# A change to a kernel

A Trainium2 kernel in raw Bass. Each change is traced through the code before it is run; then its result is given, and at the end why.

## The inputs

From the reference program:

~~~python
D_MODEL = 1024
BATCH = 1
SEQ = 512
DEPTH = 1
H_A = 8
DQK_A = D_MODEL // 16
DV_A = D_MODEL // 8
QK_A = H_A * DQK_A
V_A = H_A * DV_A
CHUNK = 64
CONV_K = 4
H_B = 8
HD_B = D_MODEL // 8
W_B = H_B * HD_B
QBLK = 128
D_FF = 4 * D_MODEL
EPS = 1e-6
IN_SIZES = (QK_A, QK_A, V_A, V_A, H_A, H_A, W_B, W_B, W_B, D_MODEL, D_MODEL)
IN_COLS = sum(IN_SIZES)
N_MIXERS = 2
RMS_EPS = 1e-6
GN_EPS = 1e-6
NEG_INF = -1e30
NSA_HEADS = 16
NSA_HEAD_DIM = 64
NSA_KV_GROUPS = 4
NSA_Q_PER_GROUP = NSA_HEADS // NSA_KV_GROUPS
NSA_WIDTH = NSA_HEADS * NSA_HEAD_DIM
NSA_KV_WIDTH = NSA_KV_GROUPS * NSA_HEAD_DIM
CMP_BLOCK = 32
CMP_STRIDE = 16
CMP_HIDDEN = 256
SLC_BLOCK = 64
SLC_TOPN = 16
SLC_Q_BLOCK = 32
WIN_SIZE = 512
WIN_Q_BLOCK = 128
FORCED_SCORE = 1e3
NSA_PROJ = NSA_WIDTH + 6 * NSA_KV_WIDTH + 3 * NSA_HEADS + 3 * NSA_WIDTH
REL_BUCKETS = 32
REL_MAX_DIST = 128
RET_HEADS = 4
RET_QK_DIM = 256
RET_V_DIM = 512
RET_QK_WIDTH = RET_HEADS * RET_QK_DIM
RET_CHUNK = 128
def setup_inputs(seed=0):
    out = dict(first_inputs(seed))
    for name, value in second_inputs(seed + 1).items():
        if name != "x":
            out[name + "_2"] = value
    return out
def setup_inputs(seed=0):
    import zlib
    import numpy as np
    out = dict(_drawn_inputs(seed))
    spreads = {}
    factors = {'b_gate': 8.0, 'sb_q_norm_g': 3.121, 'sb_k_norm_g': 2.911, 'nsa_cmp_k_pos_2': 2.681}
    for name, (base, spread) in spreads.items():
        noise = np.random.default_rng([zlib.crc32(name.encode()), seed]).standard_normal(out[name].shape)
        drawn = base * np.exp(spread * noise) if base else spread * noise
        out[name] = __import__('jax').numpy.asarray(drawn.astype(out[name].dtype))
    for name, factor in factors.items():
        out[name] = (out[name] * factor).astype(out[name].dtype)
    return out
~~~

## The kernel

This version passes the check below. Parts that the changes do not touch are left out, as marked.

~~~python
from contextlib import ExitStack
import numpy as np
import concourse.bass as bass
from concourse import mybir
ALU = mybir.AluOpType
ACT = mybir.ActivationFunctionType
AX_X = mybir.AxisListType.X
F32 = mybir.dt.float32
F32R = mybir.dt.float32r
P = 128
S = 512
D = 1024
TB = S // P
KT = D // P
SLAB = 256
EPS = 1e-6
HA = 8
DQK = 64
HB = 8
HD = 128
DFF = 4 * D
HN = 16
DH = 64
GN = 4
NCMP = 31
CSTRIDE = 16
CLEN = 32
BUCKETS = 32
NEG = -1e30
QA, KA, VA, OA, IF = 0, 512, 1024, 2048, 3072
QB, KB, VB, GA, GB = 3088, 4112, 5136, 6160, 7184
NQ, NKC, NVC, NKS, NVS, NKW, NVW, NG, NZ = 0, 1024, 1280, 1536, 1792, 2048, 2304, 2560, 2608
CAUSAL_AT = (0, 512, 1024, 896)
CAUSAL_W = (512, 384, 256, 128)
CAUSAL = 1280
ROWS_AT = (896, 1024, 512, 0)
ROWS_W = (128, 256, 384, 512)
V_MIX, V_MLP, V_PRE, V_MNORM, V_CONV, V_BGATE, V_POSK, V_POSV, V_QN, V_KN, V_ROWS = (
    0, 8, 16, 24, 32, 64, 80, 96, 112, 113, 114)
C_ID, C_TRI, C_NEG, C_MIN, C_STRIP, C_VALID, C_ALL = 0, 128, 256, 384, 512, 592, 596
REV = S + P
OH_REV, OH_W = 1024, 1024 + REV
VEC_PARTS = (("mix_g", (V_MIX, 8)), ("mlp_g", (V_MLP, 8)), ("pre_g", (V_PRE, 8)),
             ("mnorm_g", (V_MNORM, 8)), ("conv_w", (V_CONV, 32)), ("b_gate", (V_BGATE, 16)),
             ("pos_k", (V_POSK, 16)), ("pos_v", (V_POSV, 16)), ("qn_g", (V_QN, 1)), ("kn_g", (V_KN, 1)))
ACT_VECS = 5
def constants():
    j = np.arange(P)[:, None]
    s = np.arange(P)[None, :]
    c = np.zeros((P, C_ALL), np.float32)
    c[:, C_ID:C_ID + P] = j == s
    c[:, C_TRI:C_TRI + P] = np.where(j >= s, -1.0, 0.0)
    c[:, C_NEG:C_NEG + P] = -1.0
    c[:, C_MIN:C_MIN + P] = np.where(j < s, -NEG, NEG)
    c[:, C_STRIP + 39] = 1.0
    t = np.arange(TB)[None, :] * P + j
    c[:, C_VALID:C_VALID + TB] = t >= CLEN - 1
    return c
def bucket_table():
    dist = np.concatenate([np.arange(OH_REV) - 511, 511 - np.arange(OH_W - OH_REV)])
    n = np.maximum(dist, 0)
    half = BUCKETS // 2
    large = half + (np.log(np.maximum(n, 1) / half) / np.log(128 / half) * half + 1e-9).astype(int)
    bucket = np.where(n < half, n, np.minimum(large, BUCKETS - 1))
    t = (bucket[None, :] == np.arange(BUCKETS)[:, None]) & (dist >= 0)[None, :]
    return np.concatenate([t, (dist < 0)[None, :]]).astype(np.float32)
class Order:
    def __init__(self, eng, sem):
        self.eng, self.sem, self.n, self.shift = eng, sem, 0, 0
    def link(self, ins):
        ins.then_inc(self.sem, 1)
        self.n += 1
        self.eng.wait_ge(self.sem, self.n + self.shift)
def program(nc, a, out):
    with ExitStack() as ctx:
        def sem(name):
            return ctx.enter_context(nc.semaphore(name))
        base = -(-nc.sbuf_base // 64) * 64
        top = [base]
        def sb(name, shape, dt=F32, at=None):
            size = int(np.prod(shape[1:])) * 4
            if at is None:
                at = top[0]
                top[0] += -(-size // 32) * 32
                assert top[0] <= nc.sbuf_usable_end, (name, top[0])
            return nc.alloc_sbuf_tensor_at(name, shape, dt, offset=at)
# ... lines 87 to 92 left out
        arena = top[0]
        K16 = 16384
# ... lines 95 to 121 left out
        qn = sb("qn", [P, 8, S], at=arena)
# ... lines 123 to 133 left out
        cmp_in = [sb("cmp_in_k", [P, 16, GN * NCMP], at=arena + 5 * K16),
                  sb("cmp_in_v", [P, 16, GN * NCMP], at=arena + 4 * K16)]
        cbias = sb("cbias", [P, TB, NCMP, HN], at=arena + 4 * K16 + 8192)
        clog = [sb(f"clog{i}", [P, HN, NCMP], at=arena + 3 * K16 + 8192 * i) for i in range(2)]
        cpt = sb("cpt", [NCMP, HN, P], at=arena + 4 * K16)
        probs = [sb(f"probs{i}", [P, CAUSAL], at=arena + 5 * K16 + 5120 * i) for i in range(2)]
        probs_t = sb("probs_t", [P, CAUSAL], at=arena + 5 * K16 + 10240)
        y2 = sb("y2", [P, TB, D], at=arena)
# ... lines 142 to 158 left out
        table = sb("table", [BUCKETS + 1, HN])
        w2k = sb("w2k", [P, 2, DH], at=arena + 5 * K16 + 8192)
        w2v = sb("w2v", [P, 2, DH], at=arena + 5 * K16 + 8704)
        hid = sb("hid", [P, 2, GN * NCMP], at=arena + 5 * K16 + 9216)
        onehot = sb("onehot", [BUCKETS + 1, OH_W], at=t1 + 4096)
        bias_rev_sb = sb("bias_rev_sb", [HN, 640], at=t1 + 4096 + 4 * OH_W)
        bias_fwd_sb = sb("bias_fwd_sb", [P, 8, HN], at=t1 + 4096 + 4 * OH_W + 2560)
        gq_s = sb("gq_s", [P, 1])
        mn_q = sb("mn_q", [P, HA])
        half_bg = sb("half_bg", [P, HA])
        kc = sb("kc", [P, 2, NCMP])
        vc = sb("vc", [NCMP, GN, DH])
        cmax = sb("cmax", [P, HN])
        csum = sb("csum", [P, 2, HN])
        rmax = sb("rmax", [P, 2, TB])
# ... lines 174 to 176 left out
        ps_g = ctx.enter_context(nc.psum_tensor("ps_g", [P, 2, 512], F32))
        ps_z = ctx.enter_context(nc.psum_tensor("ps_z", [P, 1536], F32))
        ps_t = ctx.enter_context(nc.psum_tensor("ps_t", [P, 1536], F32))
        ident = cst[:, C_ID:C_ID + P]
        def col(v, k):
            return vec[:, v + k:v + k + 1]
        def row_picker(i, rows_):
            at = C_STRIP + 39 - i
            return cst[:, at:at + rows_]
        def spread(i, k, m=P):
            return cst[0:k, C_ID + i:C_ID + i + 1].broadcast_to([k, m])
# ... lines 188 to 212 left out
        gates_ready = sem("gates_ready")
# ... lines 214 to 252 left out
        cmp_ready = sem("cmp_ready")
        hid_mm = sem("hid_mm")
        hid_ready = sem("hid_ready")
        kvc_mm = sem("kvc_mm")
        kvc_ready = sem("kvc_ready")
        cb_mm = sem("cb_mm")
        cb_ready = sem("cb_ready")
        c_scores = sem("c_scores")
        c_log = sem("c_log")
        c_exp = sem("c_exp")
        c_t = sem("c_t")
        c_tc = sem("c_tc")
        c_pv = sem("c_pv")
# ... lines 266 to 279 left out
        W, NW = a["w_in"], a["nsa_w_in"]
        slabs = []
        def add(kind, mat, col0, n, row0=0, w=SLAB):
            first = len(slabs)
            for i in range(n):
                slabs.append((mat, row0, col0 + i * w, w, kind, i))
            return first
        N_QA = add("conv", W, QA, 4)
        N_IF = add("if", W, IF, 1, w=P)
        N_VA = add("va", W, VA, 4)
        N_QB = add("qb", W, QB, 8)
        N_VB = add("vb", W, VB, 4)
        N_OA = add("oa", W, OA, 4)
        N_GA = add("ga", W, GA, 4)
        N_GB = add("gb", W, GB, 4)
        N_WO = add("wo", a["w_out"], 0, 4)
        N_MLP = len(slabs)
# ... lines 297 to 299 left out
        N_NQ = add("nq", NW, NQ, 4)
        N_KC = add("nkc", NW, NKC, 1)
        N_VC = add("nvc", NW, NVC, 1)
        N_NG = add("ng", NW, NG, 1, w=P)
        N_KS = add("nks", NW, NKS, 1)
        N_KW = add("nkw", NW, NKW, 1)
        N_VS = add("nvs", NW, NVS, 1)
        N_VW = add("nvw", NW, NVW, 1)
        N_NZ = add("nz", NW, NZ, 12)
        N_NO = add("no", a["nsa_w_out"], 0, 4)
        N_ALL = len(slabs)
        MLP_SLABS = 8
        SB_CUT = 4
        FEATURE = {"conv", "if", "ng", "qb", "oa", "ga", "gb", "up", "nq", "nkc", "nvc", "nks", "nkw"}
        BY_ACT = {"norm": 1, "conv": 1, "no": 1, "oa": 1, "ga": 1, "gb": 2, "up": 2, "nz": 1}
        BY_DVE = {"gb": 1, "up": 1}
        norm_before = {N_QA, N_MLP, N_NQ, N_NO}
        tile_of, norm_tile_of, kinds = {}, {}, []
        def tiles_of(n):
            return slabs[n][3] // P if slabs[n][4] in FEATURE else TB
# ... lines 320 to 330 left out
        MLP_TILES = tile_of[N_MLP + MLP_SLABS] - tile_of[N_MLP]
        CMP_TILES = (((N_VS, 2),), ((N_VS, 3), (N_VW, 0)), ((N_VW, 1),), ((N_VW, 2), (N_VW, 3)))
        def end_tile(n):
            return tile_of[n] + tiles_of(n)
        def wait_tile_free(eng, t, r=0):
            eng.wait_ge(tile_free[t % 2], t // 2 + 1 + MLP_TILES // 2 * r)
        def split_hi(act, n, r=0):
            if n >= N_ALL:
                return
            b, w = n % 2, slabs[n][3]
            extra = n >= N_IF and b == N_IF % 2
            act.wait_ge(raw_landed[b], 16 * (n // 2 + 1 + extra) + 16 * (MLP_SLABS // 2) * r)
            if n >= 2:
                act.wait_ge(tile_ready, tile_of[n - 1] + MLP_TILES * r)
            nc.scalar.activation(w_hi[b][:, :, 0:w], w_raw[b][:, :, 0:w], ACT.Copy).then_inc(hi_done, 1)
        def split_lo(dve, n, r=0):
            if n >= N_ALL:
                return
            b, w = n % 2, slabs[n][3]
            dve.wait_ge(hi_done, n + 1 + MLP_SLABS * r)
            nc.vector.tensor_tensor(w_lo[b][:, :, 0:w], w_raw[b][:, :, 0:w],
                                    w_hi[b][:, :, 0:w].bitcast(F32), ALU.subtract).then_inc(lo_done, 1)
        def mm_tile(pe, n, i, first_tile=None, hi=act_hi, lo=act_lo, r=0, ks=range(KT),
                    activation_ready=None):
            t, kind = tile_of[n] + i, slabs[n][4]
            b, w = n % 2, slabs[n][3]
            pe.wait_ge(lo_done, n + 1 + MLP_SLABS * r)
            wait_tile_free(pe, t - 2, r)
            m = slice(i * P, (i + 1) * P)
            for k in ks:
                if activation_ready is not None and i == 0:
                    activation_ready(k)
                if first_tile is not None and i == 0 and (t - first_tile - k) % 2:
                    wait_tile_free(pe, first_tile + k, r)
                if kind in FEATURE:
                    o = ps_g[:, t % 2, :]
                    three = ((w_hi[b][:, k, m], hi[:, k, :]), (w_hi[b][:, k, m], lo[:, k, :]),
                             (w_lo[b][:, k, m], hi[:, k, :]))
                else:
                    o = ps_g[:, t % 2, 0:w]
                    three = ((hi[:, k, m], w_hi[b][:, k, 0:w]), (hi[:, k, m], w_lo[b][:, k, 0:w]),
                             (lo[:, k, m], w_hi[b][:, k, 0:w]))
                for j, (stationary, moving) in enumerate(three):
                    mm = nc.tensor.matmul(o, stationary, moving, start=(k == 0 and j == 0),
                                          stop=(k == KT - 1 and j == 2))
            if ks[-1] == KT - 1:
                mm.then_inc(tile_ready, 1)
        def mm_slab(pe, n, first_tile=None, hi=act_hi, lo=act_lo, r=0, activation_ready=None):
            for i in range(tiles_of(n)):
                mm_tile(pe, n, i, first_tile, hi, lo, r, activation_ready=activation_ready)
        def feature_bank(n, k):
            if k < 2:
                return ps_g[:, (norm_tile_of[n] + k) % 2, :]
            k -= 2
            return (ps_z, ps_t)[k // 3][:, k % 3 * 512:(k % 3 + 1) * 512]
        def feature_tiles(pe, n, src, scaled, block_ready, between=None):
            t0 = norm_tile_of[n]
            def turn(b, ks):
                for k in ks:
                    moving = diag[:, b, :] if scaled else ident
                    mm = nc.tensor.matmul(feature_bank(n, k)[:, b * P:(b + 1) * P],
                                          src[:, b, k * P:(k + 1) * P], moving, start=True, stop=True)
                    if b == TB - 1:
                        mm.then_inc(tile_ready if k < 2 else norm_done, 1)
# ... lines 395 to 405 left out
            turn(TB - 1, range(KT))
        def features_ready(pe, n, which):
            def wait(k):
                if k >= 2:
                    pe.wait_ge(norm_lo, 6 * which + k - 1)
                elif k == 1:
                    wait_tile_free(pe, norm_tile_of[n] + 1)
            return wait
        def tile_done(eng, t, r=0):
            eng.wait_ge(tile_ready, t + 1 + MLP_TILES * r)
        def after_act(eng, t, k, r=0):
            eng.wait_ge(ev_act, act_count[t] + k + ACT_ROUND * r)
        def after_dve(eng, t, k, r=0):
            eng.wait_ge(ev_dve, dve_count[t] + k + DVE_ROUND * r)
        m0, m1 = tile_of[N_MLP], tile_of[N_MLP + MLP_SLABS]
        ACT_ROUND = act_count[m1] - act_count[m0]
        DVE_ROUND = dve_count[m1] - dve_count[m0]
        def act_feature_tile(act, n, k, which, gain):
            if k < 2:
                tile_done(act, norm_tile_of[n] + k)
            else:
                act.wait_ge(norm_done, 6 * which + k - 1)
            scale = 1.0 if gain is None else col(gain, k)
            nc.scalar.activation(act_hi[:, k, :], feature_bank(n, k), ACT.Copy,
                                 scale=scale).then_inc(ev_act if k < 2 else norm_hi, 1)
        def dve_feature_tile(dve, n, k, which, gain):
            t = norm_tile_of[n] + k
            if k < 2:
                after_act(dve, t, 1)
            else:
                dve.wait_ge(norm_hi, 6 * which + k - 1)
            src, hi = feature_bank(n, k), act_hi[:, k, :].bitcast(F32)
            if gain is None:
                ins = nc.vector.tensor_tensor(act_lo[:, k, :], src, hi, ALU.subtract)
            else:
                ins = nc.vector.scalar_tensor_tensor(act_lo[:, k, :], src, col(gain, k), hi, ALU.mult,
                                                     ALU.subtract)
            ins.then_inc(tile_free[t % 2] if k < 2 else norm_lo, 1)
        def act_evacuate(act, n, i, r=0):
            kind, s = slabs[n][4], slabs[n][5]
            t = tile_of[n] + i
            g, free = t % 2, tile_free[t % 2]
            f = 2 * s + i
            cols = slice(s * SLAB, (s + 1) * SLAB)
            if kind == "conv":
                wait_tile_free(act, t)
                nc.scalar.activation(qk_a[:, f, :], conv_t[:, g, :], ACT.Silu).then_inc(ev_act, 1)
                return
            if kind in ("if", "wo", "down"):
                return
            tile_done(act, t, r)
            if kind in ("va", "vb"):
                dst = v_a if kind == "va" else v_b
                nc.scalar.copy(dst[:, i, cols], ps_g[:, g, 0:SLAB]).then_inc(free, 1)
            elif kind == "qb":
                dst = q_b[:, f, :] if f < HB else k_b[:, f - HB, :]
                nc.scalar.copy(dst, ps_g[:, g, :]).then_inc(free, 1)
            elif kind in ("oa", "ga"):
                bias = 0.0 if kind == "oa" else half_bg[:, f:f + 1]
                nc.scalar.activation(ev_t[:, g, :], ps_g[:, g, :], ACT.Tanh, bias=bias,
                                     scale=0.5).then_inc(ev_act, 1)
            elif kind == "gb":
                nc.scalar.activation(ev_t[:, g, :], ps_g[:, g, :], ACT.Sigmoid,
                                     bias=col(V_BGATE, 8 + f)).then_inc(ev_act, 1)
                after_dve(act, t, 1)
                nc.scalar.copy(y_hi[:, f, :], ev_t[:, g, :]).then_inc(ev_act, 1)
            elif kind == "up":
                nc.scalar.activation(ev_t[:, g, :], ps_g[:, g, :], ACT.Relu).then_inc(ev_act, 1)
                after_dve(act, t, 1, r)
                nc.scalar.copy(up_hi[:, f, :], relu_t[:, g, :]).then_inc(ev_act, 1)
            elif kind == "nq":
                half = f // 2 % 2
                for e in range(2):
                    dst = qn[64 * half:64 * half + 64, 4 * (f // 4) + (2 * f + e) % 4, :]
                    ins = nc.scalar.mul(dst, ps_g[64 * e:64 * e + 64, g, :], DH ** -0.5)
                ins.then_inc(free, 1)
            elif kind in ("nkc", "nvc"):
                pair = pairk if kind == "nkc" else pairv
                for e in range(2):
                    src = ps_g[64 * e:64 * e + 64, g, :]
                    nc.scalar.copy(pair[0:64, 2 * i + e, :], src)
                    ins = nc.scalar.copy(pair[64:128, 2 * i + e, 0:S - 1], src[:, 1:S])
                ins.then_inc(free, 1)
            elif kind in ("nks", "nkw"):
                dst = ks if kind == "nks" else kw
                nc.scalar.copy(dst[:, i, :], ps_g[:, g, :]).then_inc(free, 1)
            elif kind in ("nvs", "nvw"):
                dst = vs if kind == "nvs" else vw
                nc.scalar.copy(dst[:, i, :], ps_g[:, g, 0:SLAB]).then_inc(free, 1)
            elif kind == "ng":
                nc.scalar.activation(gate_f[:], ps_g[0:48, g, :], ACT.Tanh, scale=0.5).then_inc(free, 1)
            elif kind == "no":
                nc.scalar.activation(ev_t[:, g, 0:SLAB], ps_g[:, g, 0:SLAB], ACT.Square,
                                     accum_out=ssq_y[:, i, s:s + 1]).then_inc(ev_act, 1)
            elif kind == "nz":
                nc.scalar.activation(ev_t[:, g, 0:SLAB], ps_g[:, g, 0:SLAB], ACT.Tanh,
                                     scale=0.5).then_inc(ev_act, 1)
        def dve_evacuate(dve, order, n, i, r=0):
# ... lines 504 to 566 left out
        NORM_PARTS = ((0, TB - 1), (TB - 1, TB))
        def act_rms(act, which, block_there):
            for p, (b0, b1) in enumerate(NORM_PARTS):
                for b in range(b0, b1):
                    block_there(b)
                    ins = nc.scalar.activation(squares[b][:], x_sb[:, b, :], ACT.Square,
                                               accum_out=ssq[:, which, b:b + 1])
                ins.then_inc(sq_done, 1)
                act.wait_ge(var_ready, 2 * which + p + 1)
                nc.scalar.activation(rstd[:, which, b0:b1], ssq[:, which, b0:b1],
                                     ACT.Sqrt).then_inc(std_ready, 1)
        def dve_rms(dve, order, which):
            for p, (b0, b1) in enumerate(NORM_PARTS):
                dve.wait_ge(sq_done, 2 * which + p + 1)
                v = ssq[:, which, b0:b1]
                nc.vector.tensor_scalar(v, v, 1.0 / D, EPS, ALU.mult, ALU.add).then_inc(var_ready, 1)
                dve.wait_ge(std_ready, 2 * which + p + 1)
                r = rstd[:, which, b0:b1]
                order.link(nc.vector.reciprocal(r, r))
                for b in range(b0, b1):
                    nc.vector.tensor_scalar(diag[:, b, :], ident, rstd[:, which, b:b + 1], None,
                                            ALU.mult).then_inc(diag_ready, 1)
        block = ctx.enter_context(nc.Block())
        @block.sync
        def _(sp):
            def load_slab(n):
                mat, row0, col0, w, _, _ = slabs[n]
                if n >= 2:
                    sp.wait_ge(lo_done, n - 1)
                parts = ((0, 0, 32), (32, HA, w - 32)) if n == N_IF else ((0, 0, w),)
                for at, skip, m in parts:
                    src = mat[row0:row0 + D, col0 + skip:col0 + skip + m]
                    sp.dma_start(w_raw[n % 2][:, :, at:at + m], src.rearrange("(k p) n -> p k n", p=P))\
                        .then_inc(raw_landed[n % 2], 16)
# ... lines 601 to 609 left out
            with sp.Fori(0, 4) as r:
                for j in range(MLP_SLABS):
# ... lines 612 to 615 left out
                    else:
                        src = down_rows[:, bass.ds(r, 1), :, (j - 4) * SLAB:(j - 3) * SLAB]
                        src = src.rearrange("p q k n -> p (q k) n")
                    sp.dma_start(w_raw[n % 2][:], src).then_inc(raw_landed[n % 2], 16)
            for n in range(N_NQ, N_ALL):
                if n == N_KC:
# ... lines 622 to 638 left out
        def _(pe):
            def turn_vectors():
                pe.wait_ge(vec_in, 16 * ACT_VECS)
                pe.wait_ge(vec_in_pool, 16 * (len(VEC_PARTS) - ACT_VECS + 2))
                nc.tensor.transpose(ps_g[:, 0, 0:V_ROWS], vec_rows[:], ident[0:V_ROWS, 0:V_ROWS])\
                    .then_inc(vec_t, 1)
                pe.wait_ge(vec_ready, 1)
            feature_tiles(pe, N_QA, x_sb, True, lambda b: pe.wait_ge(diag_ready, b + 1), turn_vectors)
            for n in range(N_QA, N_QA + 4):
                mm_slab(pe, n, activation_ready=features_ready(pe, n, 0) if n == N_QA else None)
# ... lines 649 to 670 left out
            for h in range(HA):
# ... lines 672 to 696 left out
                nc.tensor.matmul(ps_t[0:40, 1024:1024 + P], row_picker(h, 40), decay[:, 0:P],
                                 start=(h == 0), stop=False, skip_group_check=True).then_inc(a_pv, 1)
                mm_tile(pe, n, 1)
                pe.wait_ge(a_den, h + 1)
# ... lines 701 to 706 left out
            for j in range(16):
# ... lines 708 to 715 left out
                if j >= 8:
# ... lines 717 to 719 left out
                    for i in (2 * (j - 8), 2 * (j - 8) + 1):
# ... lines 721 to 723 left out
                        nc.tensor.matmul(ps_z[:, at:at + 512], spread(i, 16), stat_row[:],
                                         start=True, stop=True).then_inc(b_bc, 1)
                    h = j - 8
                    if h >= 2:
                        pe.wait_ge(a_y, h - 1)
                    nc.tensor.matmul(ps_t[:, 512 * (h % 2):512 * (h % 2) + 512], spread(h, HA),
                                     rows[2][:], start=True, stop=True).then_inc(a_bc, 1)
            def sb_values(h):
                pe.wait_ge(b_attn, h + 1)
# ... lines 733 to 778 left out
            for n in range(N_WO, N_WO + 4):
                mm_slab(pe, n, tile_of[N_GB] if n == N_WO else None, y_hi, y_lo)
            feature_tiles(pe, N_MLP, x_sb, True, lambda b: pe.wait_ge(diag_ready, TB + b + 1))
            with pe.Fori(0, 4) as r:
                for j in range(4):
                    mm_slab(pe, N_MLP + j, r=r,
                            activation_ready=features_ready(pe, N_MLP, 1) if j == 0 else None)
                for j in range(4, MLP_SLABS):
                    mm_slab(pe, N_MLP + j, tile_of[N_MLP] if j == 4 else None, up_hi, up_lo, r=r)
            feature_tiles(pe, N_NQ, x_sb, True, lambda b: pe.wait_ge(diag_ready, 2 * TB + b + 1))
            for n in range(N_NQ, N_KS + 1):
                mm_slab(pe, n, activation_ready=features_ready(pe, n, 2) if n == N_NQ else None)
            def compress(which, w1):
                pe.wait_ge(cmp_ready, which + 1)
                if which == 0:
                    pe.wait_ge(w1_in, 64)
# ... lines 795 to 798 left out
                for m in range(2):
                    for k in range(16):
                        mm = nc.tensor.matmul(ps_t[:, m * 512:m * 512 + GN * NCMP],
                                              w1[:, k, m * P:(m + 1) * P], cmp_in[which][:, k, :],
                                              start=(k == 0), stop=(k == 15))
                mm.then_inc(hid_mm, 1)
            compress(0, w1k)
            wait_tile_free(pe, tile_of[N_NG])
# ... lines 807 to 812 left out
            for g in range(GN):
                half = 64 * (g % 2)
                for m in range(2):
                    mm = nc.tensor.matmul(ps_z[half:half + 64, g // 2 * NCMP:(g // 2 + 1) * NCMP],
                                          w2k[:, m, :], hid[:, m, g * NCMP:(g + 1) * NCMP],
                                          start=(m == 0), stop=(m == 1))
            mm.then_inc(kvc_mm, 1)
            compress(1, w1v)
            mm_tile(pe, N_KW, 1)
            def cmp_scores(b):
                if b == 0:
                    pe.wait_ge(kvc_ready, 1)
                    wait_tile_free(pe, end_tile(N_NQ + 3) - 1)
                    wait_tile_free(pe, end_tile(N_NQ + 3) - 2)
                else:
                    pe.wait_ge(c_log, b)
                for h in range(HN):
                    g, half = h // 4, 64 * (h // 4 % 2)
                    at = 512 * (g % 2) + (4 * (g // 2) + h % 4) * NCMP
                    mm = nc.tensor.matmul(ps_z[:, at:at + NCMP],
                                          qn[half:half + 64, 4 * (g // 2) + h % 4, b * P:(b + 1) * P],
                                          kc[half:half + 64, g // 2, :], start=True, stop=True)
                mm.then_inc(c_scores, 1)
            def cmp_transposes(b):
                pe.wait_ge(c_exp, b + 1)
                for q in range(4):
                    if 4 * b + q >= 2:
                        pe.wait_ge(c_tc, 4 * b + q - 1)
                    for h in range(4):
                        mm = nc.tensor.transpose(
                            ps_t[0:NCMP, 512 * (q % 2) + h * P:512 * (q % 2) + (h + 1) * P],
                            clog[b % 2][:, 4 * q + h, :], ident)
                    mm.then_inc(c_t, 1)
            def cmp_values(b):
                pe.wait_ge(c_tc, 4 * b + 4)
                if b == 0:
                    pe.wait_ge(kvc_ready, 2)
                    pe.wait_ge(gates_ready, 1)
                else:
                    pe.wait_ge(c_out, b)
                for h in range(HN):
                    o = (ps_z if h < 8 else ps_t)[:, 1024 + h % 8 * DH:1024 + (h % 8 + 1) * DH]
                    mm = nc.tensor.matmul(o, cpt[:, h, :], vc[:, h // 4, :], start=True, stop=True)
                mm.then_inc(c_pv, 1)
            cmp_scores(0)
            pe.wait_ge(hid_ready, 2)
            for g in range(GN):
                for m in range(2):
                    mm = nc.tensor.matmul(ps_z[0:NCMP, 1024 + g * DH:1024 + (g + 1) * DH],
                                          hid[:, m, g * NCMP:(g + 1) * NCMP], w2v[:, m, :],
                                          start=(m == 0), stop=(m == 1))
            mm.then_inc(kvc_mm, 1)
            mm_tile(pe, N_VS, 0)
            mm_tile(pe, N_VS, 1)
# ... lines 867 to 873 left out
            def unit(u):
                h = u % HN
                g = h // 4
                half = 64 * (g % 2)
                return h, g, half, (ks, kw)[u // HN], (vs, vw)[u // HN]
            def scores(u):
                h, g, half, keys, _ = unit(u)
                if u == 0:
                    pe.wait_ge(c_out, TB)
                else:
                    pe.wait_ge(s_max, u)
                for b in range(TB):
                    at, w = ROWS_AT[b], ROWS_W[b]
                    mm = nc.tensor.matmul(ps_z[:, at:at + w],
                                          qn[half:half + 64, 4 * (g // 2) + h % 4, b * P:(b + 1) * P],
                                          keys[half:half + 64, g // 2, 0:w], start=True, stop=True)
                mm.then_inc(s_scores, 1)
# ... lines 891 to 927 left out
        def _(act):
# ... lines 929 to 938 left out
            for n in range(N_QA, N_QB):
# ... lines 940 to 947 left out
                if n == N_VA + 2:
                    act.wait_ge(gate_dve, 1)
                    nc.scalar.activation(rows[1][:], rows[1][:], ACT.Exp, scale=-1.0).then_inc(gate_act, 1)
            for h in range(HA):
                n = N_QB + h
# ... lines 953 to 968 left out
            for j in range(16):
# ... lines 970 to 977 left out
                if j < 8:
                    for i in (2 * j, 2 * j + 1):
                        if i >= 2:
                            act.wait_ge(b_stat, i - 1)
                        src = q_b[:, i, :] if i < HB else k_b[:, i - HB, :]
                        nc.scalar.activation(sqs[:, i % 2, :], src, ACT.Square).then_inc(b_sq, 1)
                if j == 6:
                    act.wait_ge(a_fin_d, 1)
# ... lines 986 to 990 left out
            def sb_out(h):
                act.wait_ge(b_pv, h + 1)
                nc.scalar.copy(yb_f[:, h, :], ps_t[:, 512 * (h % 2):512 * (h % 2) + 512]).then_inc(b_out, 1)
            for h in range(HB):
                n = N_OA + h
# ... lines 996 to 1009 left out
                if h:
                    act.wait_ge(b_pv, h)
                nc.scalar.activation(attn_b[:], z, ACT.Exp).then_inc(b_attn, 1)
                act_evacuate(act, n, 1)
            sb_out(HB - 1)
# ... lines 1015 to 1028 left out
                act_feature_tile(act, N_NQ, k, 2, V_PRE)
            def hidden(which):
                act.wait_ge(hid_mm, which + 1)
                if which:
                    act.wait_ge(kvc_mm, 1)
                for m in range(2):
                    ins = nc.scalar.activation(hid[:, m, :], ps_t[:, m * 512:m * 512 + GN * NCMP],
                                               ACT.Silu)
                ins.then_inc(hid_ready, 1)
            for n in range(N_NQ, N_KS + 1):
                split_hi(act, n + 1)
# ... lines 1040 to 1047 left out
            act_evacuate(act, N_KW, 1)
            def cmp_exp(b):
                act.wait_ge(c_log, b + 1)
                nc.scalar.activation(clog[b % 2][:], clog[b % 2][:], ACT.Exp).then_inc(c_exp, 1)
            split_hi(act, N_VS + 1)
            cmp_exp(0)
            act_evacuate(act, N_VS, 0)
            act_evacuate(act, N_VS, 1)
            for b in range(TB):
                if b:
                    act.wait_ge(c_pv, b)
                for q in range(4):
                    act.wait_ge(c_t, 4 * b + q + 1)
                    nc.scalar.copy(cpt[:, 4 * q:4 * q + 4, :],
                                   ps_t[0:NCMP, 512 * (q % 2):512 * (q % 2) + 512]
                                   .rearrange("p (h t) -> p h t", t=P)).then_inc(c_tc, 1)
                if b < TB - 1:
                    cmp_exp(b + 1)
                for n, i in CMP_TILES[b]:
# ... lines 1067 to 1069 left out
            def exps(u):
                act.wait_ge(s_max, u + 1)
                for b in range(TB):
                    p = probs[u % 2][:, ROWS_AT[b]:ROWS_AT[b] + ROWS_W[b]]
                    ins = nc.scalar.activation(p, p, ACT.Exp, bias=rneg[:, u % 2, b:b + 1],
                                               accum_out=rsum[:, u % 2, b:b + 1])
                ins.then_inc(s_probs, 1)
            exps(0)
            for u in range(32):
# ... lines 1079 to 1081 left out
                if u:
                    act.wait_ge(s_pv, u)
                nc.scalar.copy(probs_t[:, 0:512], ps_t[:, 0:512]).then_inc(s_ta, 1)
                if u < 31:
                    exps(u + 1)
# ... lines 1087 to 1102 left out
        def _(dve):
# ... lines 1104 to 1108 left out
            nc.vector.tensor_copy(vec[:], ps_g[:, 0, 0:V_ROWS]).then_inc(vec_ready, 1)
            dve.wait_ge(vec_ready, 1)
            order.link(nc.vector.tensor_scalar(gq_s[:], col(V_QN, 0), HD ** -0.5, None, ALU.mult))
            nc.vector.tensor_scalar(mn_q[:], vec[:, V_MNORM:V_MNORM + HA], 0.25, None, ALU.mult)
            order.link(nc.vector.tensor_scalar(half_bg[:], vec[:, V_BGATE:V_BGATE + HA], 0.5, None, ALU.mult))
            split_lo(dve, 0)
            for k in range(KT):
                dve_feature_tile(dve, N_QA, k, 0, V_MIX)
            for n in range(N_QA, N_QB):
# ... lines 1118 to 1121 left out
                if n == N_QA:
                    dve.wait_ge(oh_mm, 1)
                    nc.vector.tensor_copy(bias_rev_sb[:], ps_t[0:HN, 512:1152]).then_inc(oh_cp, 1)
                    nc.vector.tensor_copy(bias_fwd_sb[:], ps_t[:, 1152:1152 + 8 * HN]
                                          .rearrange("p (c h) -> p c h", h=HN)).then_inc(oh_cp, 1)
                if n == N_VA:
                    wait_tile_free(dve, tile_of[N_IF])
# ... lines 1129 to 1212 left out
                dve_feature_tile(dve, N_NQ, k, 2, V_PRE)
            for n in range(N_NQ, N_KS + 1):
                split_lo(dve, n + 1)
            dve.wait_ge(gates_mm, 1)
            nc.vector.tensor_scalar(gates_n[:], ps_t[:, 1024:1024 + TB * 48]
                                    .rearrange("p (b c) -> p b c", c=48), 1.0, 0.25, ALU.add,
                                    ALU.mult).then_inc(gates_ready, 1)
            split_lo(dve, N_KW + 1)
            dve.wait_ge(kvc_mm, 1)
            nc.vector.tensor_copy(kc[:], ps_z[:, 0:2 * NCMP].rearrange("p (t c) -> p t c", c=NCMP))\
                .then_inc(kvc_ready, 1)
            def cmp_logits(b):
                dve.wait_ge(c_scores, b + 1)
                if b == 0:
                    dve.wait_ge(cb_ready, 16 * TB)
                    dve.wait_ge(hid_mm, 2)
                if b >= 2:
                    dve.wait_ge(c_t, 4 * (b - 1))
                log = clog[b % 2]
                for e in range(2):
                    for gg in range(2):
                        hs = slice(8 * gg + 4 * e, 8 * gg + 4 * e + 4)
                        at = 512 * e + 4 * gg * NCMP
                        ins = nc.vector.tensor_tensor(
                            log[:, hs, :], ps_z[:, at:at + 4 * NCMP].rearrange("p (h c) -> p h c", c=NCMP),
                            cbias[:, b, :, hs].rearrange("p c h -> p h c"), ALU.add)
                order.link(ins)
                order.link(nc.vector.tensor_reduce(cmax[:], log[:], AX_X, ALU.max))
                nc.vector.tensor_tensor(log[:], log[:], cmax[:].unsqueeze(2).broadcast_to([P, HN, NCMP]),
                                        ALU.subtract).then_inc(c_log, 1)
            def cmp_sums(b):
                dve.wait_ge(c_exp, b + 1)
                cs = csum[:, b % 2, :]
                order.link(nc.vector.tensor_reduce(cs, clog[b % 2][:], AX_X, ALU.add))
                order.link(nc.vector.reciprocal(cs, cs))
                order.link(nc.vector.scalar_tensor_tensor(cs, cs, cst[:, C_VALID + b:C_VALID + b + 1],
                                                          gates_n[:, b, 0:HN], ALU.mult, ALU.mult))
            split_lo(dve, N_VS + 1)
            cmp_logits(0)
            dve.wait_ge(gates_ready, 1)
            dve.wait_ge(kvc_mm, 2)
            nc.vector.tensor_copy(vc[:], ps_z[0:NCMP, 1024:1024 + GN * DH]
                                  .rearrange("p (g d) -> p g d", d=DH)).then_inc(kvc_ready, 1)
            cmp_sums(0)
            for b in range(TB):
                if b < TB - 1:
                    cmp_logits(b + 1)
                    cmp_sums(b + 1)
                if b == 1:
                    split_lo(dve, N_VW + 1)
                dve.wait_ge(c_pv, b + 1)
                for e, ps in enumerate((ps_z, ps_t)):
                    ins = nc.vector.tensor_tensor(
# ... lines 1266 to 1269 left out
            def row_max(u):
# ... lines 1271 to 1274 left out
                elif u == 0:
                    dve.wait_ge(c_pv, TB)
                for b in range(TB):
                    at, w = ROWS_AT[b], ROWS_W[b]
# ... lines 1279 to 1331 left out
            def mask_diagonals(t, keep):
                for b in range(TB):
                    d = t[:, CAUSAL_AT[b]:CAUSAL_AT[b] + P]
                    ins = nc.gpsimd.affine_select(out=d, in_=d, compare_op=keep, fill=0.0, base=0,
                                                  pattern=[[1, P]], channel_multiplier=-1)
                return ins
# ... lines 1338 to 1395 left out
DRAM = dict(
# ... lines 1397 to 1406 left out
def build(nc, inputs):
    arrays, aps = {}, {}
    def bring(name, arr):
        arrays[f"in_{name}"] = arr
        aps[name] = nc.dram_tensor(f"in_{name}", arr.shape, F32, kind="ExternalInput").ap()
    for name, (key, shape) in DRAM.items():
        bring(name, np.ascontiguousarray(np.asarray(inputs[key]).reshape(shape)))
    bring("cst", constants())
    bring("onehot", bucket_table())
    table = np.asarray(inputs["rel_bias_table_2"])
    bring("table", np.ascontiguousarray(np.concatenate([table, np.full((1, HN), NEG, table.dtype)])))
    aps["bias_rev"] = nc.dram_tensor("bias_rev_dram", (HN, P, REV), F32, kind="Internal").ap()
    aps["bias_fwd"] = nc.dram_tensor("bias_fwd_dram", (1024, HN), F32, kind="Internal").ap()
    out = nc.dram_tensor("out_dram", (S, D), F32, kind="ExternalOutput").ap()
    program(nc, aps, out)
    return arrays
def kernel(**inputs):
    import concourse.bacc as bacc
    from concourse.bass_utils import run_bass_kernel_spmd
    nc = bacc.Bacc("TRN2", target_bir_lowering=False, num_devices=1)
    arrays = build(nc, inputs)
    r = run_bass_kernel_spmd(nc, [arrays], core_ids=[0])
    return r.results[0]["out_dram"].reshape(1, S, D)
~~~

## The check

Each version is built for the chip and then run in the instruction-level simulator with its race detector on. The run must end, and the outputs must be finite and agree with the reference within bounds. A version can fail by a data race, a semaphore race, a deadlock, NaN or inf, wrong values, a read of memory that it has not written, or a refusal by the build. The simulator fills memory that was never written with NaN and refuses most reads of bytes that still belong to an earlier tile.

## Change 1, to the kernel above

~~~diff
--- before.py
+++ after.py
@@ -23,6 +23,7 @@
 DH = 64
 GN = 4
 NCMP = 31
+CPAD = 32
 CSTRIDE = 16
 CLEN = 32
 BUCKETS = 32
@@ -134,8 +135,9 @@
         cmp_in = [sb("cmp_in_k", [P, 16, GN * NCMP], at=arena + 5 * K16),
                   sb("cmp_in_v", [P, 16, GN * NCMP], at=arena + 4 * K16)]
         cbias = sb("cbias", [P, TB, NCMP, HN], at=arena + 4 * K16 + 8192)
-        clog = [sb(f"clog{i}", [P, HN, NCMP], at=arena + 3 * K16 + 8192 * i) for i in range(2)]
-        cpt = sb("cpt", [NCMP, HN, P], at=arena + 4 * K16)
+        clog = [sb(f"clog{i}", [P, HN, CPAD], at=arena + 3 * K16 + 8192 * i) for i in range(2)]
+        cpt = [sb(f"cpt{i}", [P, GN, P], at=arena + 4 * K16 + 2048 * i) for i in range(2)]
+        v_diag = sb("v_diag", [P, GN, 4, DH], at=arena + 4 * K16 + 4096)
         probs = [sb(f"probs{i}", [P, CAUSAL], at=arena + 5 * K16 + 5120 * i) for i in range(2)]
         probs_t = sb("probs_t", [P, CAUSAL], at=arena + 5 * K16 + 10240)
         y2 = sb("y2", [P, TB, D], at=arena)
@@ -159,15 +161,14 @@
         table = sb("table", [BUCKETS + 1, HN])
         w2k = sb("w2k", [P, 2, DH], at=arena + 5 * K16 + 8192)
         w2v = sb("w2v", [P, 2, DH], at=arena + 5 * K16 + 8704)
-        hid = sb("hid", [P, 2, GN * NCMP], at=arena + 5 * K16 + 9216)
+        hid = sb("hid", [P, 2, GN * NCMP + 1], at=arena + 5 * K16 + 9216)
         onehot = sb("onehot", [BUCKETS + 1, OH_W], at=t1 + 4096)
         bias_rev_sb = sb("bias_rev_sb", [HN, 640], at=t1 + 4096 + 4 * OH_W)
         bias_fwd_sb = sb("bias_fwd_sb", [P, 8, HN], at=t1 + 4096 + 4 * OH_W + 2560)
         gq_s = sb("gq_s", [P, 1])
         mn_q = sb("mn_q", [P, HA])
         half_bg = sb("half_bg", [P, HA])
-        kc = sb("kc", [P, 2, NCMP])
-        vc = sb("vc", [NCMP, GN, DH])
+        k_diag = sb("k_diag", [P, 2, 2, CPAD])
         cmax = sb("cmax", [P, HN])
         csum = sb("csum", [P, 2, HN])
         rmax = sb("rmax", [P, 2, TB])
@@ -253,6 +254,7 @@
         cmp_ready = sem("cmp_ready")
         hid_mm = sem("hid_mm")
         hid_ready = sem("hid_ready")
+        hid_pad = sem("hid_pad")
         kvc_mm = sem("kvc_mm")
         kvc_ready = sem("kvc_ready")
         cb_mm = sem("cb_mm")
@@ -824,42 +826,43 @@
                     pe.wait_ge(kvc_ready, 1)
                     wait_tile_free(pe, end_tile(N_NQ + 3) - 1)
                     wait_tile_free(pe, end_tile(N_NQ + 3) - 2)
-                else:
-                    pe.wait_ge(c_log, b)
-                for h in range(HN):
-                    g, half = h // 4, 64 * (h // 4 % 2)
-                    at = 512 * (g % 2) + (4 * (g // 2) + h % 4) * NCMP
-                    mm = nc.tensor.matmul(ps_z[:, at:at + NCMP],
-                                          qn[half:half + 64, 4 * (g // 2) + h % 4, b * P:(b + 1) * P],
-                                          kc[half:half + 64, g // 2, :], start=True, stop=True)
+                elif b >= 2:
+                    pe.wait_ge(c_log, b - 1)
+                for f in range(8):
+                    at = 512 * (b % 2) + f * 2 * CPAD
+                    mm = nc.tensor.matmul(ps_z[:, at:at + 2 * CPAD], qn[:, f, b * P:(b + 1) * P],
+                                          k_diag[:, f // 4, :, :], start=True, stop=True)
                 mm.then_inc(c_scores, 1)
             def cmp_transposes(b):
                 pe.wait_ge(c_exp, b + 1)
-                for q in range(4):
-                    if 4 * b + q >= 2:
-                        pe.wait_ge(c_tc, 4 * b + q - 1)
-                    for h in range(4):
-                        mm = nc.tensor.transpose(
-                            ps_t[0:NCMP, 512 * (q % 2) + h * P:512 * (q % 2) + (h + 1) * P],
-                            clog[b % 2][:, 4 * q + h, :], ident)
-                    mm.then_inc(c_t, 1)
+                if b >= 2:
+                    pe.wait_ge(c_tc, b - 1)
+                for g in range(GN):
+                    at = 512 * (b % 2) + g * P
+                    mm = nc.tensor.transpose(ps_t[:, at:at + P],
+                                             clog[b % 2][:, 4 * g:4 * g + 4, :]
+                                             .rearrange("p h c -> p (h c)"), ident)
+                mm.then_inc(c_t, 1)
             def cmp_values(b):
-                pe.wait_ge(c_tc, 4 * b + 4)
+                pe.wait_ge(c_tc, b + 1)
                 if b == 0:
                     pe.wait_ge(kvc_ready, 2)
-                    pe.wait_ge(gates_ready, 1)
                 else:
                     pe.wait_ge(c_out, b)
-                for h in range(HN):
-                    o = (ps_z if h < 8 else ps_t)[:, 1024 + h % 8 * DH:1024 + (h % 8 + 1) * DH]
-                    mm = nc.tensor.matmul(o, cpt[:, h, :], vc[:, h // 4, :], start=True, stop=True)
+                for g in range(GN):
+                    o = (ps_z if g < 2 else ps_t)[:, 1024 + g % 2 * 256:1024 + (g % 2 + 1) * 256]
+                    mm = nc.tensor.matmul(o, cpt[b % 2][:, g, :],
+                                          v_diag[:, g, :, :].rearrange("p h d -> p (h d)"),
+                                          start=True, stop=True)
                 mm.then_inc(c_pv, 1)
             cmp_scores(0)
             pe.wait_ge(hid_ready, 2)
+            pe.wait_ge(hid_pad, 1)
             for g in range(GN):
                 for m in range(2):
-                    mm = nc.tensor.matmul(ps_z[0:NCMP, 1024 + g * DH:1024 + (g + 1) * DH],
-                                          hid[:, m, g * NCMP:(g + 1) * NCMP], w2v[:, m, :],
+                    mm = nc.tensor.matmul(ps_z[:, 1024 + g * DH:1024 + (g + 1) * DH],
+                                          hid[:, m, g * NCMP:g * NCMP + CPAD].unsqueeze(1)
+                                          .broadcast_to([P, 4, CPAD]), w2v[:, m, :],
                                           start=(m == 0), stop=(m == 1))
             mm.then_inc(kvc_mm, 1)
             mm_tile(pe, N_VS, 0)
@@ -1032,7 +1035,7 @@
                 if which:
                     act.wait_ge(kvc_mm, 1)
                 for m in range(2):
-                    ins = nc.scalar.activation(hid[:, m, :], ps_t[:, m * 512:m * 512 + GN * NCMP],
+                    ins = nc.scalar.activation(hid[:, m, 0:GN * NCMP], ps_t[:, m * 512:m * 512 + GN * NCMP],
                                                ACT.Silu)
                 ins.then_inc(hid_ready, 1)
             for n in range(N_NQ, N_KS + 1):
@@ -1048,19 +1051,18 @@
             act_evacuate(act, N_KW, 1)
             def cmp_exp(b):
                 act.wait_ge(c_log, b + 1)
-                nc.scalar.activation(clog[b % 2][:], clog[b % 2][:], ACT.Exp).then_inc(c_exp, 1)
+                log = clog[b % 2][:, :, 0:NCMP]
+                nc.scalar.activation(log, log, ACT.Exp).then_inc(c_exp, 1)
             split_hi(act, N_VS + 1)
             cmp_exp(0)
             act_evacuate(act, N_VS, 0)
             act_evacuate(act, N_VS, 1)
             for b in range(TB):
-                if b:
-                    act.wait_ge(c_pv, b)
-                for q in range(4):
-                    act.wait_ge(c_t, 4 * b + q + 1)
-                    nc.scalar.copy(cpt[:, 4 * q:4 * q + 4, :],
-                                   ps_t[0:NCMP, 512 * (q % 2):512 * (q % 2) + 512]
-                                   .rearrange("p (h t) -> p h t", t=P)).then_inc(c_tc, 1)
+                act.wait_ge(c_t, b + 1)
+                if b >= 2:
+                    act.wait_ge(c_pv, b - 1)
+                nc.scalar.copy(cpt[b % 2][:], ps_t[:, 512 * (b % 2):512 * (b % 2) + 512]
+                               .rearrange("p (g t) -> p g t", t=P)).then_inc(c_tc, 1)
                 if b < TB - 1:
                     cmp_exp(b + 1)
                 for n, i in CMP_TILES[b]:
@@ -1109,6 +1111,7 @@
             nc.vector.tensor_copy(vec[:], ps_g[:, 0, 0:V_ROWS]).then_inc(vec_ready, 1)
             dve.wait_ge(vec_ready, 1)
             order.link(nc.vector.tensor_scalar(gq_s[:], col(V_QN, 0), HD ** -0.5, None, ALU.mult))
+            order.link(nc.vector.memset(k_diag[:], 0.0))
             nc.vector.tensor_scalar(mn_q[:], vec[:, V_MNORM:V_MNORM + HA], 0.25, None, ALU.mult)
             order.link(nc.vector.tensor_scalar(half_bg[:], vec[:, V_BGATE:V_BGATE + HA], 0.5, None, ALU.mult))
             split_lo(dve, 0)
@@ -1213,37 +1216,43 @@
                 dve_feature_tile(dve, N_NQ, k, 2, V_PRE)
             for n in range(N_NQ, N_KS + 1):
                 split_lo(dve, n + 1)
+            nc.vector.memset(hid[:, :, GN * NCMP:], 0.0).then_inc(hid_pad, 1)
             dve.wait_ge(gates_mm, 1)
             nc.vector.tensor_scalar(gates_n[:], ps_t[:, 1024:1024 + TB * 48]
                                     .rearrange("p (b c) -> p b c", c=48), 1.0, 0.25, ALU.add,
                                     ALU.mult).then_inc(gates_ready, 1)
             split_lo(dve, N_KW + 1)
             dve.wait_ge(kvc_mm, 1)
-            nc.vector.tensor_copy(kc[:], ps_z[:, 0:2 * NCMP].rearrange("p (t c) -> p t c", c=NCMP))\
-                .then_inc(kvc_ready, 1)
+            for e in range(2):
+                half = slice(64 * e, 64 * e + 64)
+                ins = nc.vector.tensor_copy(k_diag[half, :, e, 0:NCMP],
+                                            ps_z[half, 0:2 * NCMP].rearrange("p (t c) -> p t c", c=NCMP))
+            ins.then_inc(kvc_ready, 1)
+            dve.wait_ge(hid_mm, 2)
+            order.link(nc.vector.memset(v_diag[:], 0.0))
+            for i in range(2):
+                order.link(nc.vector.memset(clog[i][:, :, NCMP:CPAD], 0.0))
             def cmp_logits(b):
                 dve.wait_ge(c_scores, b + 1)
                 if b == 0:
                     dve.wait_ge(cb_ready, 16 * TB)
-                    dve.wait_ge(hid_mm, 2)
                 if b >= 2:
-                    dve.wait_ge(c_t, 4 * (b - 1))
-                log = clog[b % 2]
-                for e in range(2):
-                    for gg in range(2):
-                        hs = slice(8 * gg + 4 * e, 8 * gg + 4 * e + 4)
-                        at = 512 * e + 4 * gg * NCMP
-                        ins = nc.vector.tensor_tensor(
-                            log[:, hs, :], ps_z[:, at:at + 4 * NCMP].rearrange("p (h c) -> p h c", c=NCMP),
-                            cbias[:, b, :, hs].rearrange("p c h -> p h c"), ALU.add)
+                    dve.wait_ge(c_t, b - 1)
+                log = clog[b % 2][:, :, 0:NCMP]
+                for gg in range(2):
+                    at = 512 * (b % 2) + 4 * gg * 2 * CPAD
+                    ins = nc.vector.tensor_tensor(
+                        log[:, 8 * gg:8 * gg + 8, :].rearrange("p (e r) c -> p e r c", e=2),
+                        ps_z[:, at:at + 8 * CPAD].rearrange("p (r e c) -> p e r c", e=2, c=CPAD)[:, :, :, 0:NCMP],
+                        cbias[:, b, :, 8 * gg:8 * gg + 8].rearrange("p c (e r) -> p e r c", e=2), ALU.add)
                 order.link(ins)
-                order.link(nc.vector.tensor_reduce(cmax[:], log[:], AX_X, ALU.max))
-                nc.vector.tensor_tensor(log[:], log[:], cmax[:].unsqueeze(2).broadcast_to([P, HN, NCMP]),
+                order.link(nc.vector.tensor_reduce(cmax[:], log, AX_X, ALU.max))
+                nc.vector.tensor_tensor(log, log, cmax[:].unsqueeze(2).broadcast_to([P, HN, NCMP]),
                                         ALU.subtract).then_inc(c_log, 1)
             def cmp_sums(b):
                 dve.wait_ge(c_exp, b + 1)
                 cs = csum[:, b % 2, :]
-                order.link(nc.vector.tensor_reduce(cs, clog[b % 2][:], AX_X, ALU.add))
+                order.link(nc.vector.tensor_reduce(cs, clog[b % 2][:, :, 0:NCMP], AX_X, ALU.add))
                 order.link(nc.vector.reciprocal(cs, cs))
                 order.link(nc.vector.scalar_tensor_tensor(cs, cs, cst[:, C_VALID + b:C_VALID + b + 1],
                                                           gates_n[:, b, 0:HN], ALU.mult, ALU.mult))
@@ -1251,8 +1260,11 @@
             cmp_logits(0)
             dve.wait_ge(gates_ready, 1)
             dve.wait_ge(kvc_mm, 2)
-            nc.vector.tensor_copy(vc[:], ps_z[0:NCMP, 1024:1024 + GN * DH]
-                                  .rearrange("p (g d) -> p g d", d=DH)).then_inc(kvc_ready, 1)
+            for r in range(4):
+                rows_r = slice(CPAD * r, CPAD * (r + 1))
+                ins = nc.vector.tensor_copy(v_diag[rows_r, :, r, :], ps_z[rows_r, 1024:1024 + GN * DH]
+                                            .rearrange("p (g d) -> p g d", d=DH))
+            ins.then_inc(kvc_ready, 1)
             cmp_sums(0)
             for b in range(TB):
                 if b < TB - 1:
~~~

### Trace

1. The hunks in order.
 - `CPAD = 32`.
 - `clog` becomes [P,16,32], `cpt` two [P,4,128] slots, and `v_diag` [P,4,4,64] is new at arena+4*K16+4096.
 - `hid` gains a column per m. `kc` and `vc` go, and `k_diag` [P,2,2,32] comes. Semaphore `hid_pad` is new.
 - PE: `cmp_scores` uses ps_z bank b%2, `cmp_transposes` ps_t bank b%2, and `cmp_values` has four matmuls. The v projection yields 128 rows.
 - ACT: `hidden` writes 124 columns, exp is sliced, and there is one `cpt` copy per b.
 - DVE: memsets of `k_diag`, the `hid` pad, `v_diag` and the `clog` pads. There are also block copies, new logits views, and an earlier `hid_mm` wait.

2. Bytes. Each `cpt` slot is 4*128*4 = 2048, so offsets 0..2048 and 2048..4096. `v_diag` is 4*4*64*4 = 4096, so 4096..8192, and `cbias` begins at 8192. `hid` is 2*125*4 = 1000, so 9216..10216, below `probs_t` at 10240; `w2v` ends at 9216. `clog` is 2048 inside its 8192 spacing. In the running allocation 256+1024 bytes give way to 512, so the total shrinks. No overlap appears among the printed live buffers.

3. Who uses the area under `cpt` and `v_diag` before? `cmp_in_v` covers 0..7936 of it, read by `compress(1, w1v)`. The `v_diag` memset follows `dve.wait_ge(hid_mm, 2)`, which the last matmul of that compress increments. The `cpt` copies follow `c_t`, which later PE matmuls raise, and the Trainium skill says matmuls complete in program order. Both writes are ordered.

4. Scores layout. `nq` puts head 2f+e of group g in half g%2, slot 4*(g//2)+h%4. Slot f thus holds an even group below and an odd group above. With K=128, `k_diag[:, f // 4, :, :]` is nonzero for e=0 on rows 0-63 and for e=1 on rows 64-127. The zeros come from the early memset, joined by `order.link`, before the half copies. Column 64f+32e+c gets head 8*(f//4)+4e+f%4. For f=5 and e=1 that is head 13, in group 3 as needed. Eight matmuls of 64 columns fill exactly one bank.

5. Does `cmp_logits` read the same layout? For gg=1, r=1, e=1 it reads 256+64+32 = 352 = 5*64+32 and writes log row 8+4+1 = 13, with `cbias` column 13. These agree. Each view has three free dims (e, r, c). The skill describes tensor_tensor's layout as three 3-D patterns and takes partitions separately, so they fit. Only one input is PSUM.

6. Score banks: b=0 in bank 0, b=1 in bank 1 without a wait, b=2 after `c_log` 1, b=3 after `c_log` 2. Is bank 1 free at b=1? Its last printed users are the N_NQ feature banks, whose `norm_lo` waits stand in the first slab of that pass. The `kc` evacuation read bank 0 only, and `kvc_ready` 1 covers it. At b=2, `c_log` 1 is raised by the subtraction after the linked reads of bank 0. No bank is written under a reader.

7. `clog` reuse. Logits(2) waits `c_t` 1, raised after the transposes of block 0; logits(3) waits 2. The sums of the old block are earlier on DVE and linked. The pads 31:32 are zeroed and linked before logits(0), and later writes touch 0:31 only. Exp is sliced too, so column 31 stays 0. The pad memset on both slots now comes before `c_scores`. What might still hold those bytes is w1 data, a left-out placement; both compress calls are finished at `hid_mm` 2. The other left-out buffers cannot be judged.

8. Transposes and `cpt`. Block b uses ps_t bank b%2. b=0 and b=1 follow `hid_ready` 2, so the hidden reads of both banks are done. b=2 waits `c_tc` 1 and b=3 waits 2. ACT copy b waits `c_t` b+1, and from b=2 `c_pv` b-1: at b=2, values(0) has finished with slot 0. Totals are now 4 for each of `c_t` and `c_tc`, and every printed wait uses the new scale.

9. The v projection. `hid[:, m, 31g:31g+32]` is repeated four times as stationary, giving 128 columns. `spread` already describes a step-0 stationary operand, and the skill states no bar on one. g=3 reads column 124. Who writes it? The DVE memset of `hid[:, :, GN * NCMP:]` does, and PE waits `hid_pad` 1. ACT writes only 0:124, so the bytes stay apart. For g<3 column 31 is the next group's first value, finite. Rows 32r+c of bank 2 all hold group g's v.

10. `v_diag` copies rows 32r..32r+31 into block r after the linked zero fill. `cpt` partition 32h+c meets `v_diag` row 32h+c, nonzero for column block h only. Row 31 of each block is finite and meets probability 0. Output for g=1, h=2 is at 1024+256+128, the old place of head 6. Reads start at partitions 0, 32, 64 and 96, on quadrant edges in source and destination alike.

11. Removed wait: `pe.wait_ge(gates_ready, 1)` in `cmp_values(0)`. It guarded ps_t bank 2, where the gates matmul result sits. DVE waits `gates_ready` 1 before the copies that raise `kvc_ready` to 2, and PE waits `kvc_ready` 2. The order survives. The removed 16-step `c_tc` waits guarded half-bank reuse now covered in step 8.

12. Only the last of several copies carries the increment to `kvc_ready`. The skill calls VectorE's queue strict FIFO and says an op does not start until the pipe before it empties, so the last completion follows the earlier ones. DVE-to-DVE overwrites and reads after writes are linked: memset, then copy; tensor_tensor, then reduce.

13. Does the earlier `hid_mm` 2 wait make a cycle? It now holds `split_lo(N_VS + 1)`. PE reaches compress(1) with slabs up to N_KW, whose splits are issued before. `compress(0)` waits `w1_in` 64, and no printed wait of compress(1) asks for N_VW. compress(1) is partly left out; no printed line asks more of DVE. In the b loop, values(1) needs `c_out` 1, DVE needs `c_exp` 2 and `c_pv` 1, and ACT needs `c_t` 1 and `c_log` 2. Each is raised earlier, provided the left-out PE loop runs transposes, next scores, values. No cycle is visible.

14. The `hid` pad memset comes before compress(0), earlier than ACT's first write of `hid`. It follows `split_lo(N_KS + 1)`, thus `tile_ready` through N_NG, so MLP and norm reads on PE are past. The new bytes 10208..10216 have no printed owner at that time.

15. Weighing: no fault has been met. The riskiest new access is g=3's read of `hid` column 124, closed by `pe.wait_ge(hid_pad, 1)`; next is `v_diag` over `cmp_in_v`, closed by `hid_mm` 2. Remaining doubt lies in the builder's view of the [P,4,32] stationary and in left-out buffer placements. The forecast is a pass.

Verdict before the run: it passes the check (chance of passing: 83 in 100).

### Result

The version was refused by the build.

~~~text
AssertionError: matmul: the stationary operand (lhsT) lowers to [[250, 128], [0, 4], [1, 32]], which must be a [K, M] pattern with exactly one free dimension (got 3 dims including the partition dim); slice or rearrange lhsT so its free dims merge (the compiler back end: "RHS AP can only have one free dimension")
  line 1439, in kernel: arrays = build(nc, inputs)
  line 1433, in build: program(nc, aps, out)
  line 640, in program: @block.tensor
  line 863, in _: mm = nc.tensor.matmul(ps_z[:, 1024 + g * DH:1024 + (g + 1) * DH],
~~~

## Trying a fix

The message rejects the stationary operand of the v projection. `hid[:, m, g * NCMP:g * NCMP + CPAD]` has 32 columns, and `.unsqueeze(1).broadcast_to([P, 4, CPAD])` puts a step-0 dimension before them. In [[250, 128], [0, 4], [1, 32]], 250 is the row of `hid`, 2*125 elements. Steps 0 and 1 cannot merge into one free dimension over 4*32 columns. `spread` repeats a single column, so one step-0 dimension suffices there; change 1 introduced this two-dimension form. The repair must put the same 32 rows in every partition block, with one free dimension in the stationary operand. Four 32-column matmuls into `ps_z` partitions 32r to 32r+31 do that without a replicated buffer. The other new stationary operands are single slices or merge contiguously.

~~~diff
--- before.py
+++ after.py
@@ -860,9 +860,9 @@
             pe.wait_ge(hid_pad, 1)
             for g in range(GN):
-                for m in range(2):
-                    mm = nc.tensor.matmul(ps_z[:, 1024 + g * DH:1024 + (g + 1) * DH],
-                                          hid[:, m, g * NCMP:g * NCMP + CPAD].unsqueeze(1)
-                                          .broadcast_to([P, 4, CPAD]), w2v[:, m, :],
-                                          start=(m == 0), stop=(m == 1))
+                for r in range(4):
+                    for m in range(2):
+                        mm = nc.tensor.matmul(ps_z[CPAD * r:CPAD * (r + 1), 1024 + g * DH:1024 + (g + 1) * DH],
+                                              hid[:, m, g * NCMP:g * NCMP + CPAD], w2v[:, m, :],
+                                              start=(m == 0), stop=(m == 1))
             mm.then_inc(kvc_mm, 1)
             mm_tile(pe, N_VS, 0)
~~~

Each stationary operand is now one contiguous run of 32 columns. The four outputs fill all 128 partitions, and each pair over m closes before the next group opens in its quadrant. The last matmul still raises `kvc_mm` once, so counts and space are unchanged. New risk lies in the output starting at partition 96. Hidden faults may remain in the four-dimensional logits views or in left-out waits on the rescaled `c_t` and `c_tc`. A pass is likelier than not. Chance of passing: 72 in 100.

The patched version passed the check.

The run confirms the split: the builder takes the 32-column operands and outputs starting at partition 96, and the outputs agree within bounds in the simulator; the patched version was not run on a chip. The patch cures the fault for the check and keeps `v_diag`, `k_diag` and the wider tiles. It gives up the single 128-column stationary operand: the v projection now takes 32 matmuls instead of 8, still with one `kvc_mm` increment.

## Why change 1 failed

The rule that decides the case comes from the message: the stationary operand must be a [K, M] pattern with exactly one free dimension. Here the outer dimension of 4 would merge into the inner one of 32 only if its step equalled the inner run of 32, and a repeat has step 0. Before the change the operand was `hid[:, m, g * NCMP:(g + 1) * NCMP]`, one contiguous run, so the rule was met without any merge.

On a chip. The build refuses this version, so no program exists and nothing reaches a chip.

The trace in hindsight. Step 9 went wrong. It wrote "`spread` already describes a step-0 stationary operand, and the skill states no bar on one." Step 0 was not the question. Writing `spread` and the new operand in step and count form from the printed lines would have shown one free dimension against two, so the precedent does not match. The step closed without a check of the operand's own form, and step 15 named the same doubt without following it.

Step 12 also overstates the engine. The Trainium skill's VectorE page says a next op that is not held starts earlier, and that the DRAIN is not a data-visibility fence. Empty-pipe ordering therefore does not by itself show that the last copy's increment covers the earlier ones. The conclusion has a better ground on the same page: each of these copies starts in another quadrant than the one before it, so by the page's model it is held until every earlier Vector instruction has finished. The patched version keeps those copies and their single increment.

Two smaller slips did not decide the case. Step 11 speaks of half-bank reuse, but `512 * (q % 2)` with four transposes of `P` columns fills 512 FP32 columns, which is a whole PSUM bank; the removed `c_tc` waits guarded the reuse of whole banks. Step 14 puts the `hid` pad memset before compress(0) and before ACT's first write of `hid`, but no printed wait orders it so. What the read of column 124 needs is to follow the memset, which `pe.wait_ge(hid_pad, 1)` ensures, and ACT writes other bytes.

To carry over. When a change broadcasts or reshapes a matmul's stationary operand, write its free dimensions as step and count pairs and check that they merge into one. A passing step-0 operand is a precedent only if it has the same number of unmerged dimensions.
